# A change to a kernel

A Trainium2 kernel in Tile. Each change is traced through the code before it is run; then its result is given, and at the end why.

## The inputs

From the reference program:

~~~python
D_MODEL = 1024
BATCH = 1
SEQ = 512
DEPTH = 2
CTX_LEN = 256
GRID_W = 64
POOL_WIDTH = D_MODEL // 4
POOL_WINDOWS = (2, 4, 8, 16)
POOL_GROUP = POOL_WIDTH // len(POOL_WINDOWS)
SGU_WIDTH = D_MODEL // 4
SGU_HEADS = 4
SGU_HEAD_DIM = SGU_WIDTH // SGU_HEADS
SGU_CHUNK = 128
ATTN_WIDTH = D_MODEL - POOL_WIDTH - SGU_WIDTH
HEAD_DIM = 64
N_HEADS = ATTN_WIDTH // HEAD_DIM
N_KV_HEADS = 2
KV_GROUP = N_HEADS // N_KV_HEADS
KV_WIDTH = N_KV_HEADS * HEAD_DIM
Q_BLOCK = 128
ROPE_THETA = 10000.0
ROPE_AXIS_FREQS = HEAD_DIM // 4
MIX_WIDTH = POOL_WIDTH + SGU_WIDTH + ATTN_WIDTH
OFF_POOL = 0
OFF_U = OFF_POOL + POOL_WIDTH
OFF_V = OFF_U + SGU_WIDTH
OFF_Q = OFF_V + SGU_WIDTH
OFF_K = OFF_Q + ATTN_WIDTH
OFF_VAL = OFF_K + KV_WIDTH
IN_WIDTH = OFF_VAL + KV_WIDTH
N_EXPERTS = 16
EXPERT_FF = D_MODEL
EC_CAPACITY_FACTOR = 2
DN_ALPHA = (2 * DEPTH) ** 0.25
DN_BETA = (8 * DEPTH) ** -0.25
LN_EPS = 1e-6
kernel_name = "hybrid_pool_sgu_gqa_ec_moe_deepnorm"
~~~

The reference program's inputs, by name, type and shape:

~~~text
x: float32 [1, 512, 1024]
c: float32 [1, 1024]
ctx: float32 [1, 256, 1024]
c_ctx: float32 [1024]
w_mod: float32 [2, 1024, 6144]
b_mod: float32 [2, 6144]
w_in: float32 [2, 1024, 1536]
pool_w: float32 [2, 4, 64, 64]
pool_scale: float32 [2, 256]
sgu_g: float32 [2, 4, 64]
sgu_w: float32 [2, 4, 128, 128]
sgu_b: float32 [2, 4, 128]
q_g: float32 [2, 64]
k_g: float32 [2, 64]
w_out: float32 [2, 1024, 1024]
ln1_g: float32 [2, 1024]
ln1_b: float32 [2, 1024]
w_router: float32 [2, 1024, 16]
w1: float32 [2, 16, 1024, 1024]
w3: float32 [2, 16, 1024, 1024]
w2: float32 [2, 16, 1024, 1024]
ln2_g: float32 [2, 1024]
ln2_b: float32 [2, 1024]
~~~

## The kernel

This version passes the check below. Parts that the changes do not touch are left out, as marked.

~~~python
import math
from contextlib import ExitStack
import numpy as np
import concourse.bass as bass
import concourse.tile as tile
from concourse import mybir
F32 = mybir.dt.float32
F32R = mybir.dt.float32r
I32 = mybir.dt.int32
U32 = mybir.dt.uint32
AF = mybir.ActivationFunctionType
OP = mybir.AluOpType
AX = mybir.AxisListType
PSUM = bass.MemoryType.PSUM
D = 1024
KC = 8
S = 512
C = 256
LT, CT = 4, 2
DEPTH = 2
HD = 64
# ... lines 22 to 27 stand in the diff
GRID_W = 64
WINDOWS = (2, 4, 8, 16)
# ... lines 30 to 36 stand in the diff
        if next(gens[0], None):
            n -= 1
        else:
            gens.pop(0)
class Net:
    def __init__(self, tc, a, out):
        self.tc, self.nc, self.a, self.out = tc, tc.nc, a, out
        self.n = 0
# ... lines 45 to 56 left out
    def T(self, pool, shape, tag, dt=F32, bufs=None):
        self.n += 1
        return pool.tile(list(shape), dt, name=f"{tag}_{self.n}", tag=tag, bufs=bufs)
    def P(self, tag):
        return self.T(self.ps, self.banks[tag][1], tag, bufs=self.banks[tag][0])
    def psum(self, stack, **banks):
        self.banks = {t: (n, [128, 512 * b]) for t, (n, b) in banks.items()}
        self.ps = self.pool("ps", space=PSUM, stack=stack)
    def tap(self, name, ap):
        if name in self.a: self.nc.gpsimd.dma_start(self.a[name], ap)
    def load_half(self, name, *sel):
        src = self.a[name]
        for i in sel[:-2]:
            src = src[i]
# ... lines 71 to 76 left out
    def setup(self):
        nc, a, tc = self.nc, self.a, self.tc
        self.const = self.pool("const", side="left")
        self.small = self.pool("small", side="left")
        self.ring = self.pool("ring", side="left")
# ... lines 82 to 86 left out
        self.sil = load("cc", [128, KC, 32])
        self.ident = load("ident", [128, 128])
        nc.scalar.activation(self.sil, self.sil, AF.Silu)
        self.mh = self.T(cst, [128, 16], "mh")
        nc.vector.memset(self.mh, -0.5)
        self.bcol = self.T(cst, [128, DEPTH, 48], "bcol")
        nc.gpsimd.dma_start(self.bcol, a["b_cols"])
        self.selb = self.T(cst, [128, 2, 128], "selb")
# ... lines 95 to 105 stand in the diff
    def tokens(self, t, s):
        return t.rearrange("(t p h) f -> t p (h f)", p=128, h=(2, 4)[s])
    def mod_group(self, l, g, wm=None):
        nc, a = self.nc, self.a
        kind, half = divmod(g, 2)
        wm = wm or self.load_cols("w_mod", l, 512 * g)
        ps = self.P("bk")
        for k in range(KC):
            t = k % 4
            nc.tensor.matmul(ps[32 * t:32 * t + 32, :], self.sil[:, k, :], wm[k], start=k < 4, stop=k >= 4)
        if kind in (2, 5):
            part = self.T(self.small, [128, 512], "gpart", bufs=2)
            nc.scalar.activation(part, ps, AF.Copy)
            nc.gpsimd.dma_start(part[2:3, :], a["b_mod"][l:l + 1, g * 512:(g + 1) * 512])
            self.gpart[l, kind, half] = part
            return
        part = self.T(self.small, [128, 512], "mpart", bufs=1)
# ... lines 123 to 125 left out
        dst = self.cols[l, kind][:, 4 * half:4 * half + 4, :]
        pt = self.P("bk")
        for c in range(4):
            nc.tensor.transpose(pt[:, 128 * c:128 * c + 128], part[:, 128 * c:128 * c + 128], self.ident)
        nc.vector.tensor_reduce(
            dst, pt.rearrange("p (c t s) -> p c s t", t=4, s=32)[:, :, 0:2, :], axis=AX.X, op=OP.add)
        nc.vector.tensor_add(dst, dst, self.bcol[:, l, 4 * g:4 * g + 4, None].to_broadcast([128, 4, 2]))
        if kind in (1, 4):
            nc.vector.tensor_scalar(dst, dst, 1.0, None, op0=OP.add)
    def rstd(self, ss, n, scale, tag):
        nc = self.nc
        v = self.T(self.small, [128, n], tag + "v", bufs=4)
        nc.vector.tensor_scalar(v, ss, scale, EPS, op0=OP.mult, op1=OP.add)
        r = self.T(self.small, [128, n], tag + "r", bufs=4)
        nc.gpsimd.tensor_tensor(r, v, self.mh[:, :n], op=OP.pow)
        return r
    def normalized(self, src, dst, st=None):
        nc = self.nc
        if st is None:
# ... lines 145 to 156 stand in the diff
        nc.vector.tensor_sub(lo, src, hi.bitcast(F32))
    def mm3(self, ps, ahi, alo, bhi, blo, start, stop):
        nc = self.nc
        nc.tensor.matmul(ps, ahi, bhi, start=start, stop=False)
        nc.tensor.matmul(ps, ahi, blo, start=False, stop=False)
        nc.tensor.matmul(ps, alo, bhi, start=False, stop=stop)
    def mixer(self, l, xs, left, prev):
        nc, a = self.nc, self.a
        last = l == DEPTH - 1
        NT = LT + CT
        streams = [(0, 0, LT)] + ([] if last else [(1, LT, CT)])
        both = [(0, 0, LT), (1, LT, CT)]
# ... lines 169 to 176 left out
        def norm(t):
# ... lines 178 to 183 left out
        def half0(h):
            if h == 0:
                for t in range(LT):
                    fetch(t)
                for t in range(LT):
                    norm(t)
            if l == 0:
                self.mod_group(l, 2 + h)
            if h == 0:
                for t in range(LT, NT):
                    fetch(t)
            if l == 0:
                self.mod_group(l, h)
            if h == 0:
                for t in range(LT, NT):
# ... lines 199 to 204 stand in the diff
        hc = self.T(mx, [128, KC, 768], "cathi", F32R, bufs=1)
        hcl = self.T(mx, [128, KC, 768], "catlo", F32R, bufs=1)
        wl_stack = ExitStack()
        wl = self.pool("wl", side=self.A, stack=wl_stack)
        at_stack = ExitStack()
        def columns(k):
            if k == 4:
                half0(1)
            for s, t0, n in both:
                ps = self.P("bk")
                for i in range(n):
                    nc.tensor.transpose(ps[:, 128 * i:128 * i + 128], xh[t0 + i][:, 128 * k:128 * k + 128], self.ident)
                full = self.T(pre, [128, 512], "full", bufs=4)
                f, c = full[:, :128 * n], slice(128 * t0, 128 * (t0 + n))
# ... lines 219 to 222 left out
        def project(g, raw, prepare, evacuate):
            toks = list(range(NT)) if (g == 0 or not last) else list(range(LT))
# ... lines 225 to 251 left out
        at = {}
# ... lines 253 to 265 left out
        def keys():
# ... lines 267 to 286 left out
            for h in range(2):
                src = o4[:, :, h, None, :].to_broadcast([128, NT, 2, 64])
# ... lines 289 to 291 left out
            for h in range(2):
                for x in range(2):
                    for s, t0, n in both:
                        pt = self.P("bk")
# ... lines 296 to 300 left out
        def plain(dst):
            def evacuate(t, ps, n):
                n = n if isinstance(n, slice) else slice(0, n)
                src = ps[:, :n.stop - n.start]
# ... lines 305 to 309 left out
        def pooling(s, t0, n):
            for cch in range(2):
                ps = self.P("bk")
                for i in range(n):
                    src = [(i, 0 if i == 0 else (2 if i == n - 1 else 1))]
# ... lines 315 to 333 left out
        def pooled(s, t0, n):
            for cch in range(2):
                src = Z0[:, t0:t0 + n, 256 + 128 * cch:384 + 128 * cch]
# ... lines 337 to 341 left out
        def gating(s, t0, n):
# ... lines 343 to 368 left out
            for h in range(4):
                ps = self.P("bk")
# ... lines 371 to 375 left out
            cols = slice(128 * t0, 128 * (t0 + n))
            for cch in range(2):
                pt = self.P("bk")
# ... lines 379 to 383 left out
        def queries(t, qT, zq):
# ... lines 385 to 410 left out
            yield True
            q = self.T(pool, [128, 2, 512], "qT", F32R, bufs=LT if last else NT)
            for b in range(2):
                pt = self.P("bk")
                for c in range(4):
                    nc.tensor.transpose(pt[:, 128 * c:128 * c + 128],
                                        qq[:, 4 * b + c].rearrange("p x d -> p (x d)"), self.ident)
                plain(q)(b, pt, 512)
                yield True
            qT[t] = q.rearrange("p b (h q) -> p (b h) q", q=128)
        early = [keys()]
        def ahead(k):
            step(early, 5)
# ... lines 424 to 429 stand in the diff
            self.mod_group(*m)
        raw1 = self.load_cols("w_in", l, 1, 0)
        def evac1(t, ps, n):
            if "zq" not in at:
                step(early, 100)
                at["zq"] = self.T(pool, [128, NT, 512], "zq", bufs=1)
            plain(at["zq"])(t, ps, n)
        project(1, raw1, lambda k: step(early, 1), evac1)
        zq = at["zq"]
        ge = at["ge"] = self.T(pool, [128, NT, 512], "x12")
        band = at["band"] = self.T(pool, [128, 4, 5, 128], "y12")
        nc.gpsimd.dma_start(band, a["band"])
        for m in others[1:3]:
# ... lines 443 to 450 left out
        def mods(m):
# ... lines 452 to 454 left out
        for st in streams:
# ... lines 456 to 467 left out
    def attention(self, l, at, qT, put, back, tiles):
# ... lines 469 to 497 left out
        def exps(i):
# ... lines 499 to 501 left out
            for m, (j, h) in enumerate(hs):
                nc.scalar.activation(pbuf[:, i % 3, nk * m:nk * m + nk], sp[:, nk * m:nk * m + nk], AF.Exp,
                                     bias=nm[:, m:m + 1], scale=QK_SCALE, accum_out=zs[t][:, j, h:h + 1])
        def turns(i):
# ... lines 506 to 509 left out
            for b0 in range(0, n, 512):
                b1 = min(n, b0 + 512)
                pt = self.P("bk")
# ... lines 513 to 537 left out
        def scales(t):
            rz = self.T(self.small, [128, 4, 2], "arz", bufs=2)
            nc.vector.reciprocal(rz, zs[t])
            pt = self.P("bk")
# ... lines 542 to 572 left out
    def at_tiles(self, l, at_stack):
        nc, a = self.nc, self.a
        NT = LT + CT
        pool = self.pool("at", side=self.B, stack=at_stack)
        at = {"pool": pool}
# ... lines 578 to 596 left out
    def output(self, l, hc, hcl, streams, keep, ex):
        nc, a = self.nc, self.a
        last = l == DEPTH - 1
        toks = list(range(LT if last else LT + CT))
        oh_stack = ExitStack()
        oh = self.pool("oh", side=self.A, stack=oh_stack)
        op_stack = ExitStack()
        op = self.pool("op", side=self.B, stack=op_stack)
        parts = {}
        def ready(half):
            raw = self.load_cols("w_out", l, 512 * half)
            for k in range(KC):
                whi = self.T(op, [128, 512], "whi", F32R, bufs=8)
                wlo = self.T(op, [128, 512], "wlo", F32R, bufs=8)
                self.split(raw[k], whi, wlo)
# ... lines 612 to 617 stand in the diff
            for half in range(2):
                ps = self.P("bk")
                nc.tensor.matmul(ps, self.selb[:, s, :], self.gpart[l, 2, half], start=True, stop=True)
                nc.scalar.activation(gb[:, 512 * half:512 * half + 512], ps, AF.Copy)
# ... lines 622 to 632 stand in the diff
        lb = self.T(oh, [128, D], "lb")
        nc.gpsimd.dma_start(lb, a["ln"][l, 1:2].to_broadcast([128, D]))
        wr = self.T(oh, [128, KC, 32], "wr")
        nc.gpsimd.dma_start(wr, a["w_router"][l])
        logits = [self.T(self.small, [128, n, NE], f"rl{s}", bufs=1) for s, t0, n in streams]
        sh2, sc2 = self.cols[l, 3], self.cols[l, 4]
        stats = {t: self.T(oh, [128, 2, 6], f"ost{t}") for t in toks}
        def product(half, t):
            ps = self.P("s2")[:, :512] if half and t % 2 else self.P("bk")
            tk = slice(128 * t, 128 * t + 128)
            for k in range(KC):
                whi, wlo = parts[half, k]
                self.mm3(ps, hc[:, k, tk], hcl[:, k, tk], whi, wlo, k == 0, k == KC - 1)
            s = 0 if t < LT else 1
            hs = slice(512 * half, 512 * half + 512)
            tmp = self.T(op, [128, 512], "otmp", bufs=2)
            nc.vector.tensor_mul(tmp, ps, g1[s][:, hs])
            nc.vector.scalar_tensor_tensor(res[t][:, hs], res[t][:, hs], ALPHA, tmp, op0=OP.mult, op1=OP.add)
            nc.vector.bn_stats(stats[t][:, half], res[t][:, hs])
        n2s, h2s, pls = {}, {}, {}
        def norm(t):
            s, i = (0, t) if t < LT else (1, t - LT)
            self.normalized(res[t], res[t], stats[t])
# ... lines 656 to 664 stand in the diff
            for b in range(2):
                pt = self.P("bk")
                for c in range(4):
                    k = 4 * b + c
                    nc.tensor.transpose(pt[:, 128 * c:128 * c + 128], n2s[t][:, 128 * k:128 * k + 128], self.ident)
                for c in range(4):
                    k = 4 * b + c
                    pin = pt[:, 128 * c:128 * c + 128]
                    if c != 3:
                        nc.scalar.activation(h2T[:, k, :], pin, AF.Identity, bias=sh2[:, k, s:s + 1],
                                             scale=sc2[:, k, s:s + 1])
                    else:
# ... lines 677 to 683 stand in the diff
            for k in range(KC):
                c = k % 4
                nc.tensor.matmul(pl[32 * c:32 * c + 32, :128], wr[:, k, :], h2s[t][:, k, :], start=k < 4, stop=k >= 4)
            part = self.T(oh, [128, 128], "lpart", bufs=2)
            nc.scalar.activation(part, pl[:, :128], AF.Copy)
            pt = self.P("po")
            nc.tensor.transpose(pt[:, :128], part, self.ident)
            nc.vector.tensor_reduce(logits[s][:, i, :],
                                    pt[:, :128].rearrange("p (t e) -> p e t", e=32)[:, 0:NE, :],
                                    axis=AX.X, op=OP.add)
        for t in toks:
            product(0, t)
# ... lines 696 to 712 stand in the diff
            if m < nt:
                product(1, m)
                if m == nt - 1:
                    op_stack.close()
                    self.ring2 = self.pool("ring2", side=self.B, stack=ex)
                norm(m)
                if m == 2:
                    gates2()
            if m >= LAG and m - LAG < nt:
                turn(m - LAG)
# ... lines 723 to 736 stand in the diff
        rep = 128 // cap
        mx = self.T(self.small, [128, n], f"rm{s}", bufs=1)
        nc.vector.tensor_reduce(mx, lgt, axis=AX.X, op=OP.max)
        nc.vector.tensor_sub(lgt, lgt, mx[:, :, None].to_broadcast([128, n, NE]))
        nc.scalar.activation(lgt, lgt, AF.Exp)
        sm = self.T(self.small, [128, n], f"rs{s}", bufs=1)
        nc.vector.tensor_reduce(sm, lgt, axis=AX.X, op=OP.add)
        nc.vector.reciprocal(sm, sm)
        nc.vector.tensor_mul(lgt, lgt, sm[:, :, None].to_broadcast([128, n, NE]))
        pa = self.P(bank)
        for i in range(n):
            nc.tensor.transpose(pa[:NE, 128 * i:128 * i + 128], lgt[:, i, :], self.ident)
        cur = self.T(keep, [128, 512], "aff", bufs=2)[:NE]
        nc.vector.tensor_copy(cur[:, :N], pa[:NE, :N])
        yield True
        vals = self.T(self.small, [NE, rep, cap], f"rv{s}", bufs=1)
        idx = self.T(self.small, [NE, cap], f"ri{s}", U32, bufs=1)
        idf = self.T(self.small, [NE, rep, cap], f"rf{s}", bufs=1)
        for r in range(cap // 8):
            v8 = vals[:, 0, 8 * r:8 * r + 8]
            nc.vector.max(v8, cur[:, :N])
            nc.vector.max_index(idx[:, 8 * r:8 * r + 8], v8, cur[:, :N])
            if r < cap // 8 - 1:
                nxt = self.T(keep, [128, 512], "aff", bufs=2)[:NE]
                nc.vector.match_replace(nxt[:, :N], v8, cur[:, :N], -1.0)
                cur = nxt
            yield True
        for q in range(rep):
            nc.vector.tensor_copy(idf[:, q, :], idx)
            if q:
                nc.scalar.activation(vals[:, q, :], vals[:, 0, :], AF.Copy)
        pi = self.P(bank)
# ... lines 769 to 820 stand in the diff
                xg[e, s] = self.T(wk, [128, 1024 // reps[s]], f"xg{s}", bufs=3)
# ... lines 822 to 838 stand in the diff
                    ks = slice(nb * r, nb * r + nb)
                    nc.vector.tensor_mul(o[:, r], pv[:, r], sc2[:, ks, s:s + 1].to_broadcast([128, nb, cap]))
                nc.gpsimd.tensor_add(xT[e, s], xT[e, s], sh2[:, :, s:s + 1].to_broadcast([128, KC, cap]))
        def first(e, w, ids, middle=None):
            for s in ids:
                if s == 0:
                    h1[e, 0] = self.P("h")
                else:
                    c = self.P("c13")
                    h1[e, 1], h3[e, 1] = c[:, :256], c[:, 256:]
            product(w, {s: h1[e, s] for s in ids}, {s: xT[e, s] for s in ids}, middle)
            for s in ids:
                hid[e, s] = self.T(wk, [128, 1024 // reps[s]], f"hid{s}", bufs=2)
                nc.scalar.activation(hid[e, s], h1[e, s], AF.Silu)
        def third(e, w, ids):
            if 0 in ids:
                h3[e, 0] = self.P("h")
            product(w, {s: h3[e, s] for s in ids}, {s: xT[e, s] for s in ids})
            for s in ids:
# ... lines 858 to 872 stand in the diff
            for s in ids:
                rows, gates = route[s]
                y = self.T(wk, [128, 1024 // reps[s]], f"y{s}", bufs=2)
                nc.vector.scalar_tensor_tensor(y, ys[s], gates[:, e:e + 1], g2[s], op0=OP.mult, op1=OP.mult)
                nc.gpsimd.indirect_dma_start(
                    out=self.acc[l, s], out_offset=bass.IndirectOffsetOnAxis(ap=rows[:, e:e + 1], axis=0),
                    in_=y, in_offset=None, compute_op=OP.add)
        gather(0, ids[:1])
        gather(1, ids[:1])
        w1, w3, w2 = [weights(n, 0) for n in ("w1", "w3", "w2")]
        step(self.late, 1)
        inputs(0, ids[:1])
        step(self.late, 2)
        first(0, w1, ids[:1])
# ... lines 887 to 895 left out
        for e in range(1, NE + 1):
# ... lines 897 to 905 left out
            if e < NE:
                third(e, weights("w3", e), ids)
    def run(self):
        nc, a = self.nc, self.a
        self.cols, self.gpart = {}, {}
        self.setup()
        xs, prev = None, ExitStack()
        pm = ExitStack()
        self.psum(pm, **MIXER)
        for l in range(DEPTH):
            last = l == DEPTH - 1
            self.l = l
            self.A, self.B = ("left", "right") if l % 2 == 0 else ("right", "left")
            left, keep_stack = ExitStack(), ExitStack()
# ... lines 920 to 944 stand in the diff
            for s, t, i in toks:
                ms[t] = self.T(fin, [128, D], f"m{t}")
                nc.sync.dma_start(ms[t], self.tokens(self.acc[l, s], s)[i])
            lg = self.T(fin, [128, D], "lg")
            nc.scalar.dma_start(lg, a["ln"][l, 2:3].to_broadcast([128, D]))
            lb = self.T(fin, [128, D], "lb")
            nc.scalar.dma_start(lb, a["ln"][l, 3:4].to_broadcast([128, D]))
            xs = {}
            for s, t, i in toks:
                x = xs[t] = ms[t]
                self.normalized(x, x)
# ... lines 956 to 970 stand in the diff
def shape_constants():
    f = np.float32
    t = np.arange(S)
    inv = (f(10000.0) ** (-np.arange(16, dtype=f) / f(16))).astype(f)
    ang = np.concatenate([(t // GRID_W).astype(f)[:, None] * inv, (t % GRID_W).astype(f)[:, None] * inv], axis=1)
    cos, sin = np.cos(ang).astype(f), np.sin(ang).astype(f)
    rope = np.stack([np.concatenate([cos, cos], 1), np.concatenate([-sin, sin], 1)])
    rope = np.ascontiguousarray(rope.reshape(2, LT, 128, 64).transpose(2, 0, 1, 3))
    band = np.zeros((128, 4, 5, 128), f)
    L = 384
    for g, w in enumerate(WINDOWS):
        m = np.zeros((L, L), f)
# ... lines 983 to 986 left out
        band[:, g, 0] = m[0:128, 0:128]
        band[:, g, 1] = m[128:256, 128:256]
        band[:, g, 2] = m[256:384, 256:384]
        band[:, g, 3] = m[0:128, 128:256]
        band[:, g, 4] = m[256:384, 128:256]
    selb = np.zeros((128, 2, 128), f)
    for s in range(2):
# ... lines 994 to 1000 stand in the diff
    o["x"] = i["x"][0]
    o["ctx"] = i["ctx"][0]
    cc = np.zeros((128, KC, 32), f)
    cc[:, :, 0] = i["c"][0].reshape(KC, 128).T
    cc[:, :, 1] = i["c_ctx"].reshape(KC, 128).T
    o["cc"] = cc
    o["w_mod"], o["b_mod"] = i["w_mod"], i["b_mod"]
    o["b_cols"] = i["b_mod"].reshape(DEPTH, 48, 128).transpose(2, 0, 1)
    w = i["w_in"]
    q = [w[:, :, 768 + 64 * h:832 + 64 * h] for h in HEAD_ORDER]
    g0 = np.concatenate([w[:, :, 1280:1536], w[:, :, 0:256]], 2)
    o["w_in"] = np.stack([g0, np.concatenate(q, 2), w[:, :, 256:768]], 1)
    wo = i["w_out"]
    o["w_out"] = np.concatenate([wo[:, :512]] + [wo[:, 512 + 64 * h:576 + 64 * h] for h in HEAD_ORDER], 1)
# ... lines 1015 to 1045 left out
~~~

## The check

Each version is built for the chip and then run in the instruction-level simulator with its race detector on. The run must end, and the outputs must be finite and agree with the reference within bounds. A version can fail by a data race, a semaphore race, a deadlock, NaN or inf, wrong values, a read of memory that it has not written, or a refusal by the build. The simulator fills memory that was never written with NaN and refuses most reads of bytes that still belong to an earlier tile. Tile gives a tile its slot at its first write; tiles of one tag take their slots in the order in which the code first writes them, while other ready work may be reordered; a deadlock over slots is found when the kernel is built.

## Change 1, to the kernel above

~~~diff
--- before.py
+++ after.py
@@ -22,6 +22,7 @@
 NE = 16
 FF = 1024
 CAPL, CAPC = 64, 32
+CAPS, REPS = (CAPL, CAPC), (2, 4)
 EPS = 1e-6
 ALPHA = float((2 * DEPTH) ** 0.25)
 QK_SCALE = HD ** -0.5
@@ -30,7 +31,9 @@
 HEAD_ORDER = (0, 4, 1, 5, 2, 6, 3, 7)
 MIXER = {"s2": (2, 2), "po": (1, 1), "bk": (3, 1)}
 RING = 4
-RING2, RING3 = (6, 7), (8, 9)
+ORD = -1
+SPARE = 2
+RING2, RING3 = (6, 4), (8, 6)
 LAG = 2
 def step(gens, n=1):
     while n and gens:
@@ -95,11 +98,10 @@
         nc.gpsimd.dma_start(self.selb, a["selb"])
         self.part = self.T(cst, [128, 2], "partcols")
         nc.gpsimd.dma_start(self.part, a["partcols"])
-        self.xbuf = tc.dram_tile([S, D], F32, name="xbuf")
-        self.cbuf = tc.dram_tile([C, D], F32, name="cbuf")
+        self.xbuf = tc.dram_tile([S + C, D], F32, name="xbuf")
         self.tab, self.acc = {}, {}
         for l in range(DEPTH):
-            for s in range(1 if l == DEPTH - 1 else 2):
+            for s in range(0 if l == DEPTH - 1 else 2):
                 n, rep = ((LT, 2), (CT, 4))[s]
                 self.tab[l, s] = tc.dram_tile([128 * n * rep, D // rep], F32, name=f"tab{l}{s}")
                 self.acc[l, s] = tc.dram_tile([128 * n * rep, D // rep], F32, name=f"acc{l}{s}")
@@ -145,12 +147,17 @@
             st = self.T(self.small, [128, 2, 6], "lnst", bufs=4)
             for c in range(2):
                 nc.vector.bn_stats(st[:, c], src[:, 512 * c:512 * c + 512])
+        m, r = self.moments(st)
+        nc.scalar.activation(dst, src, AF.Identity, bias=self.shift(m, r), scale=r)
+    def moments(self, st):
+        nc = self.nc
         mv = self.T(self.small, [128, 2], "lnmv", bufs=4)
         nc.vector.bn_aggr(mv, st)
-        r = self.rstd(mv[:, 1:2], 1, 1.0, "ln")
+        return mv[:, 0:1], self.rstd(mv[:, 1:2], 1, 1.0, "ln")
+    def shift(self, m, r):
         nb = self.T(self.small, [128, 1], "lnnb", bufs=4)
-        nc.vector.scalar_tensor_tensor(nb, mv[:, 0:1], -1.0, r, op0=OP.mult, op1=OP.mult)
-        nc.scalar.activation(dst, src, AF.Identity, bias=nb, scale=r)
+        self.nc.vector.scalar_tensor_tensor(nb, m, -1.0, r, op0=OP.mult, op1=OP.mult)
+        return nb
     def split(self, src, hi, lo):
         nc = self.nc
         nc.scalar.activation(hi, src, AF.Copy)
@@ -199,6 +206,9 @@
                     norm(t)
             for k, w in enumerate(self.load_half("w_in", l, 0, 0, h)):
                 raw0[4 * h + k] = w
+            if h == 1 and l > 0:
+                for t in range(NT):
+                    nc.sync.dma_start(self.xbuf[128 * t:128 * t + 128], xs[t])
         half0(0)
         sh1, sc1 = self.cols[l, 0], self.cols[l, 1]
         mx = self.pool("mx", side=self.A, stack=left)
@@ -424,6 +434,8 @@
         others = []
         if l == 0:
             others = [(l, g) for g in (4, 5, 6, 7, 8, 9)]
+        else:
+            others = self.spare
         if not last:
             others += [(l + 1, g) for g in (2, 0, 3, 1)]
         for m in others[:1]:
@@ -612,6 +624,9 @@
                 parts[half, k] = whi, wlo
         ns = len(streams)
         ready(0)
+        if last:
+            self.iota = self.T(keep, [128, S], "iota")
+            nc.gpsimd.dma_start(self.iota, a["iota"].to_broadcast([128, S]))
         g1 = []
         for s in range(ns):
             gb = self.T(op, [128, D], f"g1{s}")
@@ -622,11 +637,10 @@
             g1.append(gb)
         res = {}
         for t in toks:
-            res[t] = self.T(oh, [128, D], f"res{t}")
-            if t < LT:
-                src = (a["x"] if l == 0 else self.xbuf)[128 * t:128 * t + 128]
-            else:
-                src = (a["ctx"] if l == 0 else self.cbuf)[128 * (t - LT):128 * (t - LT) + 128]
+            res[t] = self.T(keep if last else oh, [128, D], f"res{t}")
+            src = self.xbuf[128 * t:128 * t + 128]
+            if l == 0:
+                src = a["x"][128 * t:128 * t + 128] if t < LT else a["ctx"][128 * (t - LT):128 * (t - LT) + 128]
             nc.gpsimd.dma_start(res[t], src)
         lg = self.T(oh, [128, D], "lg")
         nc.gpsimd.dma_start(lg, a["ln"][l, 0:1].to_broadcast([128, D]))
@@ -656,9 +670,10 @@
             nc.gpsimd.tensor_mul(res[t], res[t], lg)
             nc.vector.tensor_add(res[t], res[t], lb)
             self.tap(f"res{l}_{t}", res[t])
-            n2 = n2s[t] = self.T(oh, [128, D], "nn", bufs=3)
+            n2 = n2s[t] = self.T(keep, [128, D], f"nn{t}") if last else self.T(oh, [128, D], "nn", bufs=3)
             self.normalized(res[t], n2)
-            nc.gpsimd.dma_start(self.tokens(self.tab[l, s], s)[i], n2)
+            if not last:
+                nc.gpsimd.dma_start(self.tokens(self.tab[l, s], s)[i], n2)
         def turn(t):
             s, i = (0, t) if t < LT else (1, t - LT)
             h2T = h2s[t] = self.T(oh, [128, KC, 128], "h2T", bufs=2)
@@ -677,7 +692,8 @@
                         nc.vector.tensor_scalar(h2T[:, k, :], pin, sc2[:, k, s:s + 1], sh2[:, k, s:s + 1],
                                                 op0=OP.mult, op1=OP.add)
             nc.scalar.activation(res[t], res[t], AF.Copy, scale=ALPHA)
-            nc.gpsimd.dma_start(self.tokens(self.acc[l, s], s)[i], res[t])
+            if not last:
+                nc.gpsimd.dma_start(self.tokens(self.acc[l, s], s)[i], res[t])
         def score(t):
             s, i = (0, t) if t < LT else (1, t - LT)
             pl = self.P("po")
@@ -696,17 +712,19 @@
         ready(1)
         for g in (10, 11):
             self.mod_group(l, g)
-        g2 = [self.T(keep, [128, 512 >> s], f"g2{s}") for s in range(ns)]
+        g2 = [self.T(keep, [128, 512 >> s], f"g2{i}") for i, s in enumerate((0, 0) if last else range(ns))]
         def gates2():
-            for s in range(ns):
+            for i, g in enumerate(g2):
+                s, flip = (0, i) if last else (i, 0)
                 ps = self.P("bk")
                 rep, n = (2, 4)[s], (512, 256)[s]
                 w = 128 // rep
                 for r in range(rep):
-                    nc.tensor.matmul(ps[w * r:w * r + w, :n], self.selb[:, s, :w],
+                    o = w * (rep - 1 - r if flip else r)
+                    nc.tensor.matmul(ps[o:o + w, :n], self.selb[:, s, :w],
                                      self.gpart[l, 5, n * r // 512][:, n * r % 512:n * r % 512 + n],
                                      start=True, stop=True)
-                nc.scalar.activation(g2[s], ps[:, :n], AF.Copy)
+                nc.scalar.activation(g, ps[:, :n], AF.Copy)
         route, routers = {}, []
         nt = len(toks)
         for m in range(nt + LAG + 1):
@@ -723,14 +741,14 @@
             if m > LAG:
                 score(m - LAG - 1)
             if m == LT + LAG:
-                routers.append(self.router(keep, logits[0], LT, 0, route, "bk"))
+                routers.append(self.router(keep, logits[0], LT, 0, route, "bk", last))
                 step(routers)
             step(routers, 2)
         step(routers, 100)
         self.late = [] if last else [self.router(keep, logits[1], CT, 1, route, "tr")]
         oh_stack.close()
-        return route, g2
-    def router(self, keep, lgt, n, s, route, bank):
+        return route, g2, n2s, res
+    def router(self, keep, lgt, n, s, route, bank, pairs=False):
         nc = self.nc
         N = 128 * n
         cap = CAPL if s == 0 else CAPC
@@ -769,52 +787,198 @@
         nc.tensor.matmul(pi[:, :NE], idf.rearrange("e r c -> e (r c)"), self.ident[:NE, :NE], start=True, stop=True)
         nc.tensor.matmul(pi[:, NE:2 * NE], vals.rearrange("e r c -> e (r c)"), self.ident[:NE, :NE],
                          start=True, stop=True)
-        rows = self.T(keep, [128, NE], f"rows{s}", I32)
-        nc.vector.tensor_scalar(rows, pi[:, :NE], float(rep), self.part[:, s:s + 1], op0=OP.mult, op1=OP.add)
+        if pairs:
+            rows = self.T(keep, [128, 2, NE // 2], "slots")
+            for r in range(2):
+                p = slice(64 * r, 64 * r + 64)
+                for x in range(2):
+                    nc.vector.tensor_copy(rows[p, x], pi[p, (r + x) % 2:NE:2])
+        else:
+            rows = self.T(keep, [128, NE], f"rows{s}", I32)
+            nc.vector.tensor_scalar(rows, pi[:, :NE], float(rep), self.part[:, s:s + 1], op0=OP.mult, op1=OP.add)
         gates = self.T(keep, [128, NE], f"gates{s}")
         nc.vector.tensor_copy(gates, pi[:, NE:2 * NE])
         route[s] = rows, gates
-        self.tap(f"rows{self.l}{s}", rows)
+        if not pairs: self.tap(f"rows{self.l}{s}", rows)
         self.tap(f"gates{self.l}{s}", gates)
-    def experts(self, l, route, streams, g2):
+    def weight_stream(self, l, hold):
         nc, a = self.nc, self.a
-        both = len(streams) == 2
-        ids = [s for s, _, _ in streams]
-        caps, reps = (CAPL, CAPC), (2, 4)
-        sh2, sc2 = self.cols[l, 3], self.cols[l, 4]
-        wk = self.wk
         rings = [(self.ring, "ring", RING), (self.ring2, "ring2", RING2[l]), (self.ring3, "ring3", RING3[l])]
         turns = [r for r in rings for _ in range(r[2])]
         count = [0]
-        def wtile():
-            pool, tag, n = turns[count[0] % len(turns)]
-            t = self.T(pool, [128, 2048], tag, bufs=n)
-            if both and count[0] == RING + RING2[l]:
-                nc.gpsimd.memset(t[:1, :1], 0.0)
-            count[0] += 1
-            return t.rearrange("p (k f) -> p k f", f=1024)
         def weights(name, e):
             res = []
             for q in range(4):
-                w = wtile()
+                pool, tag, n = turns[count[0] % len(turns)]
+                t = self.T(pool, [128, 2048], tag, bufs=n)
+                if hold and count[0] == RING + RING2[l]:
+                    hold(t)
+                count[0] += 1
+                w = t.rearrange("p (k f) -> p k f", f=1024)
                 nc.sync.dma_start(w, a[name][l, e, 256 * q:256 * q + 256].rearrange("(k p) f -> p k f", p=128))
                 res += [w[:, 0], w[:, 1]]
             return res
-        def product(w, outs, stat, middle=None):
-            steps = []
-            for q in range(5):
-                if q < 4 and 0 in outs:
-                    steps += [(0, 2 * q), (0, 2 * q + 1)]
-                if q > 0 and 1 in outs:
-                    steps += [(1, 2 * q - 2), (1, 2 * q - 1)]
-            for m, (s, k) in enumerate(steps):
-                if m == len(steps) // 2 and middle:
-                    middle()
-                cap, rep = caps[s], reps[s]
-                n = 1024 // rep
-                for t in range(rep):
-                    nc.tensor.matmul(outs[s][cap * t:cap * t + cap, :], stat[s][:, k, :],
-                                     w[k][:, n * t:n * t + n], start=k == 0, stop=k == KC - 1)
+        return weights
+    def product(self, w, outs, stat, middle=None, flip=False, between=()):
+        steps = []
+        for q in range(5):
+            if q < 4 and 0 in outs:
+                steps += [(0, 2 * q), (0, 2 * q + 1)]
+            if q > 0 and 1 in outs:
+                steps += [(1, 2 * q - 2), (1, 2 * q - 1)]
+        for m, (s, k) in enumerate(steps):
+            if m == len(steps) // 2 and middle:
+                middle()
+            cap, rep = CAPS[s], REPS[s]
+            n = 1024 // rep
+            for t in range(rep):
+                o = cap * (rep - 1 - t if flip else t)
+                self.nc.tensor.matmul(outs[s][o:o + cap, :], stat[s][:, k, :], w[k][:, n * t:n * t + n],
+                                      start=k == 0, stop=k == KC - 1)
+            step(between)
+    def turned(self, s, src):
+        n = 1024 // REPS[s]
+        pt = self.P("tr")
+        for b in range(n // 128):
+            self.nc.tensor.transpose(pt[:, 128 * b:128 * b + 128], src[:, 128 * b:128 * b + 128], self.ident)
+        return pt[:, :n].rearrange("p (b r c) -> p r b c", r=REPS[s], c=CAPS[s])
+    def hidden(self, s, hid):
+        nc = self.nc
+        pv = self.turned(s, hid)
+        hT = self.T(self.wk, [128, KC, CAPS[s]], f"hT{s}", bufs=2)
+        o = hT.rearrange("p (r b) c -> p r b c", b=8 // REPS[s])
+        for r in range(REPS[s]):
+            if r % 2:
+                nc.scalar.activation(o[:, r], pv[:, r], AF.Copy)
+            else:
+                nc.vector.tensor_copy(o[:, r], pv[:, r])
+        return hT
+    def experts_last(self, l, route, g2, rows, acc):
+        nc = self.nc
+        idx, gates = route[0]
+        sh2, sc2 = self.cols[l, 3], self.cols[l, 4]
+        wk = self.wk
+        weights = self.weight_stream(l, None)
+        oh, ohT, xT, hid, hT, ys = {}, {}, {}, {}, {}, {}
+        def select(j):
+            for x in range(2):
+                oh[j, x] = self.T(wk, [128, S], f"pick{x}", bufs=2)
+                nc.vector.tensor_scalar(oh[j, x], self.iota, idx[:, x, j:j + 1], None, op0=OP.is_equal)
+            pt = self.P("tr")
+            for t in range(LT):
+                nc.tensor.transpose(pt[:, 128 * t:128 * t + 128], oh[j, 0][:, 128 * t:128 * t + 128], self.ident)
+            ohT[j] = self.T(wk, [128, S], "pickT", bufs=1)
+            nc.scalar.activation(ohT[j], pt, AF.Copy)
+        def gather(j):
+            xT[j] = self.T(wk, [128, KC, 128], "xT", bufs=2)
+            for b in range(2):
+                pt = self.P("tr")
+                for c in range(4):
+                    k = 4 * b + c
+                    for t in range(LT):
+                        nc.tensor.matmul(pt[:, 128 * c:128 * c + 128], rows[t][:, 128 * k:128 * k + 128],
+                                         ohT[j][:, 128 * t:128 * t + 128], start=t == 0, stop=t == LT - 1)
+                for c in range(4):
+                    k = 4 * b + c
+                    pin = pt[:, 128 * c:128 * c + 128]
+                    if c % 2:
+                        nc.scalar.activation(xT[j][:, k, :], pin, AF.Identity, bias=sh2[:, k, 0:1],
+                                             scale=sc2[:, k, 0:1])
+                    else:
+                        nc.vector.tensor_scalar(xT[j][:, k, :], pin, sc2[:, k, 0:1], sh2[:, k, 0:1],
+                                                op0=OP.mult, op1=OP.add)
+        def stat(e):
+            return {0: xT[e // 2][:, :, 64 * (e % 2):64 * (e % 2) + 64]}
+        def first(e, middle):
+            h1 = self.P("h")
+            self.product(weights("w1", e), {0: h1}, stat(e), middle)
+            hid[e] = self.T(wk, [128, 512], "hid", bufs=2)
+            nc.scalar.activation(hid[e], h1, AF.Silu)
+        def third(e):
+            h3 = self.P("h")
+            self.product(weights("w3", e), {0: h3}, stat(e))
+            nc.vector.tensor_mul(hid[e], hid[e], h3)
+        def second(e, between=()):
+            j, odd = divmod(e, 2)
+            y = self.P("y")
+            self.product(weights("w2", e), {0: y}, {0: hT.pop(e)}, None, odd, between)
+            if not odd:
+                ys[j] = self.T(wk, [128, 2, 512], "y", bufs=2)
+            for r in range(2):
+                p = slice(64 * r, 64 * r + 64)
+                nc.vector.scalar_tensor_tensor(ys[j][p, (r + odd) % 2, :], y[p], gates[p, e:e + 1], g2[odd][p],
+                                               op0=OP.mult, op1=OP.mult)
+        def scatter(j):
+            for t in range(LT):
+                for h in range(2):
+                    pt = self.P("sc")
+                    nc.tensor.matmul(pt, oh[j, h][:, 128 * t:128 * t + 128], ys[j][:, h, :], start=True, stop=True)
+                    c = slice(512 * h, 512 * h + 512)
+                    nc.vector.tensor_add(acc[t][:, c], acc[t][:, c], pt)
+        final, norm = {}, {}
+        def base():
+            for m, tag in enumerate(("sc", "sc", "h", "h", "tr", "tr", "bk", "y")):
+                t, h = divmod(m, 2)
+                final[t, h] = self.P(tag)
+                nc.tensor.matmul(final[t, h], self.ident, acc[t][:, 512 * h:512 * h + 512], start=True, stop=False)
+                yield True
+        def total(t):
+            j = NE // 2 - 1
+            st = self.T(self.small, [128, 2, 6], "lnst", bufs=4)
+            for h in range(2):
+                nc.tensor.matmul(final[t, h], oh[j, h][:, 128 * t:128 * t + 128], ys[j][:, h, :],
+                                 start=False, stop=True)
+                nc.vector.bn_stats(st[:, h], final[t, h])
+            m, r = self.moments(st)
+            yield True
+            nb = self.shift(m, r)
+            for h in range(2):
+                nc.scalar.activation(acc[t][:, 512 * h:512 * h + 512], final[t, h], AF.Identity, bias=nb, scale=r)
+            yield True
+            halves = [slice(0, 512), slice(512, 1024)]
+            for h, c in enumerate(halves):
+                (nc.gpsimd if h or t % 2 else nc.vector).tensor_mul(acc[t][:, c], acc[t][:, c], norm["g"][:, c])
+            yield True
+            for c in halves:
+                nc.vector.tensor_add(acc[t][:, c], acc[t][:, c], norm["b"][:, c])
+                nc.sync.dma_start(self.out[128 * t:128 * t + 128, c], acc[t][:, c])
+            self.tap(f"x{l}_{t}", acc[t])
+            yield True
+        def turn(e):
+            hT[e] = self.hidden(0, hid.pop(e))
+        select(0)
+        gather(0)
+        for e in range(NE + 1):
+            if e < NE:
+                first(e, (lambda: turn(e - 1)) if e else None)
+            else:
+                turn(e - 1)
+            if e:
+                second(e - 1, [base()] if e == NE else ())
+            if e == NE:
+                stages = [total(t) for t in range(LT)]
+                for m in range(LT + 3):
+                    for g in stages[max(0, m - 3):m + 1][::ORD]:
+                        next(g)
+            elif e and e % 2 == 0:
+                scatter(e // 2 - 1)
+            if e == NE - 1:
+                for n, tag, i in (("g", "xT", 2), ("b", "y", 3)):
+                    norm[n] = self.T(wk, [128, D], tag, bufs=2)
+                    nc.gpsimd.dma_start(norm[n], self.a["ln"][l, i:i + 1].to_broadcast([128, D]))
+            if e % 2 == 0 and e + 2 < NE:
+                select(e // 2 + 1)
+            if e % 2 and e + 1 < NE:
+                gather((e + 1) // 2)
+            if e < NE:
+                third(e)
+    def experts(self, l, route, streams, g2):
+        nc = self.nc
+        ids = [s for s, _, _ in streams]
+        caps, reps = CAPS, REPS
+        sh2, sc2 = self.cols[l, 3], self.cols[l, 4]
+        wk = self.wk
+        weights, product = self.weight_stream(l, lambda t: nc.gpsimd.memset(t[:1, :1], 0.0)), self.product
         xg, xT, hid, hT, h1, h3 = {}, {}, {}, {}, {}, {}
         def gather(e, ids):
             for s in ids:
@@ -822,17 +986,11 @@
                 nc.gpsimd.indirect_dma_start(
                     out=xg[e, s], out_offset=None, in_=self.tab[l, s],
                     in_offset=bass.IndirectOffsetOnAxis(ap=route[s][0][:, e:e + 1], axis=0))
-        def turn(e, s, src):
-            n = 1024 // reps[s]
-            pt = self.P("tr")
-            for b in range(n // 128):
-                nc.tensor.transpose(pt[:, 128 * b:128 * b + 128], src[:, 128 * b:128 * b + 128], self.ident)
-            return pt[:, :n].rearrange("p (b r c) -> p r b c", r=reps[s], c=caps[s])
         def inputs(e, ids):
             for s in ids:
                 cap, rep = caps[s], reps[s]
                 nb = 8 // rep
-                pv = turn(e, s, xg.pop((e, s)))
+                pv = self.turned(s, xg.pop((e, s)))
                 xT[e, s] = self.T(wk, [128, KC, cap], f"xT{s}", bufs=2)
                 o = xT[e, s].rearrange("p (r b) c -> p r b c", b=nb)
                 for r in range(rep):
@@ -858,15 +1016,7 @@
                 nc.vector.tensor_mul(hid[e, s], hid[e, s], h3[e, s])
         def hidden(e):
             for s in ids:
-                pv = turn(e, s, hid.pop((e, s)))
-                nb = 8 // reps[s]
-                hT[e, s] = self.T(wk, [128, KC, caps[s]], f"hT{s}", bufs=2)
-                o = hT[e, s].rearrange("p (r b) c -> p r b c", b=nb)
-                for r in range(reps[s]):
-                    if r % 2:
-                        nc.scalar.activation(o[:, r], pv[:, r], AF.Copy)
-                    else:
-                        nc.vector.tensor_copy(o[:, r], pv[:, r])
+                hT[e, s] = self.hidden(s, hid.pop((e, s)))
         def second(e, w):
             ys = {s: self.P("yc" if s else "y")[:, :1024 // reps[s]] for s in ids}
             product(w, ys, {s: hT[e, s] for s in ids})
@@ -920,25 +1070,30 @@
             hc, hcl, streams = self.mixer(l, xs, left, prev)
             keep = self.pool("keep", side=self.B, stack=keep_stack)
             ex = ExitStack()
-            route, g2 = self.output(l, hc, hcl, streams, keep, ex)
+            route, g2, rows, acc = self.output(l, hc, hcl, streams, keep, ex)
             left.close()
             pm.close()
             pm = ExitStack()
             if last:
-                self.psum(pm, h=(3, 1), y=(2, 1), tr=(3, 1))
+                self.psum(pm, h=(2, 1), bk=(1, 1), y=(1, 1), tr=(2, 1), sc=(2, 1))
             else:
                 self.psum(pm, h=(3, 1), c13=(1, 1), y=(1, 1), yc=(1, 1), tr=(2, 1))
             self.wk = self.pool("wk", side=self.A, stack=ex)
             self.ring3 = self.pool("ring3", side=self.A, stack=ex)
             with self.tc.manual_schedule():
-                self.experts(l, route, streams, g2)
+                if last:
+                    self.experts_last(l, route, g2, rows, acc)
+                else:
+                    self.experts(l, route, streams, g2)
             ex.close()
             keep_stack.close()
             pm.close()
+            if last:
+                break
             pm, prev = ExitStack(), ExitStack()
             self.psum(pm, **MIXER)
             fin = self.pool("fin", side=self.A, stack=prev)
-            mods = [] if last else [(l + 1, g) for g in (4, 5, 6, 7, 8, 9)]
+            mods = [(l + 1, g) for g in (4, 5, 6, 7, 8, 9)]
             wm = [self.load_cols("w_mod", l, 512 * g) for l, g in mods[:2]]
             ms = {}
             toks = [(s, t, t - t0) for s, t0, n in streams for t in range(t0, t0 + n)]
@@ -956,15 +1111,9 @@
                 nc.gpsimd.tensor_mul(x, x, lg)
                 nc.vector.tensor_add(x, x, lb)
                 self.tap(f"x{l}_{t}", x)
-                if last:
-                    nc.sync.dma_start(self.out[128 * t:128 * t + 128], x)
-                if mods:
+                if len(mods) > SPARE:
                     self.mod_group(*mods.pop(0), wm.pop(0) if wm else None)
-            if not last:
-                for s, t, i in toks:
-                    nc.sync.dma_start((self.xbuf if s == 0 else self.cbuf)[128 * i:128 * i + 128], xs[t])
-        pm.close()
-        prev.close()
+            self.spare = mods
         self.es.close()
 def body(tc, a, out):
     Net(tc, a, out).run()
@@ -994,7 +1143,8 @@
         selb[s::32, s] = 1.0
         selb[2, s] = 1.0
     part = np.stack([np.arange(128) // CAPL, np.arange(128) // CAPC], 1).astype(f)
-    return {"rope": rope, "band": band, "selb": selb, "partcols": part, "ident": np.eye(128, dtype=f)}
+    return {"rope": rope, "band": band, "selb": selb, "partcols": part, "ident": np.eye(128, dtype=f),
+            "iota": np.arange(S, dtype=f)[None]}
 def layouts(i):
     f = np.float32
     o = shape_constants()
~~~

### Trace

1. The hunks, in order.
   - Constants: `CAPS`, `REPS`, `ORD`, `SPARE`; `RING2`/`RING3` for layer 1 fall from 7 and 9 to 4 and 6.
   - `setup`: one `xbuf` of 768 rows; `tab`/`acc` for layer 0 only.
   - `normalized` is split into `moments` and `shift`.
   - `half0(1)` stores `xs` to `xbuf` in layer 1; `others = self.spare`.
   - `output`: `iota`, `res`, `nn{t}` go to `keep` in the last layer; two layer-1 `g2` tiles, one flipped.
   - `router`: `pairs` gives float `slots`.
   - `weight_stream`, `product`, `turned`, `hidden` become methods.
   - `experts_last`: gather and scatter become one-hot matmuls; PSUM tags h2, bk1, y1, tr2, sc2.
   - `run`: break after the last experts; four of six mod groups run there. Inputs gain `iota`.

2. Space in layer 1's experts, per partition. Before: `ring` 32, `g2` and `aff` 6, `ring2` 56, `wk` 6+4+4+4+4 = 22, `ring3` 72: 188 KiB. After: `ring` 32; `keep` holds `res` 16, `nn` 16, `iota` 2, `g2` 4, `aff` 4 = 42; `ring2` 32; `wk` holds pick 8, pickT 2, xT 8, hid 4, hT0 4, y 8 = 34; `ring3` 48: again 188 KiB. `slots` takes 64 bytes, as `rows` did. In `output`, layer 1 has 38 KiB of `res`, `nn`, `iota`, `g2` against 39 in layer 0, and one `g1` instead of two. No overflow appears. PSUM is 2+1+1+2+2 = 8 banks.

3. Router indices. `pi[64r+c, e]` is slot c of expert e. `rows[p, x] <- pi[p, (r + x) % 2:NE:2]` gives eight columns. For x=0 partitions 0-63 hold expert 2j and 64-127 hold 2j+1; for x=1 they are swapped. Indices are below 512, exact in fp32. The copy is on VectorE from PSUM, which is allowed. Token order: `pa` holds token 128i+p, and `iota` counts 0 to 511, so `rows[t]` covers exactly the tokens that `oh[..][:, 128t:]` names.

4. Gather. `oh[j, 0]` is [128 slots, 512 tokens]; four transposes fill one `tr` bank and `ohT` holds tokens on partitions. Each `pt[:, 128c...]` sums over t=0..3 of `rows[t].T @ ohT`: features by slots. Does `start` of c=1 damage c=0? By the Trainium skill's PSUM page, `first_mm` clears bits over the whole bank, not data; group c=0 has already had its last matmul, so nothing remains to add. `stat(e)` takes the expert's 64 columns. Modulation comes after selection, as in `inputs`.

5. Products and scatter. For e odd, `o = cap * (rep - 1 - t)` puts output half 1 on partitions 0-63 and half 0 on 64-127. `ys[j][p, (r + odd) % 2]`: even, r=0 to slot 0, r=1 to slot 1; odd, r=0 (half 1) to slot 1, r=1 (half 0) to slot 0. So `ys[:,0]` is even expert above, odd below, matching `oh[j,0]`; `ys[:,1]` is odd above, even below, matching `oh[j,1]`. All four cells of `ys` are written before `scatter(j)`. `g2[1]`, filled with `flip`, has half 1 on 0-63, matching the odd `y`. `gates` is replicated over both halves.

6. Slots by tag, by hand.
   - pick (2): `select(1)` at e=0; `select(2)` at e=2, after `scatter(0)`; last `select(7)` at e=12 after `scatter(5)`.
   - pickT (1): `gather(1)` at e=1 reads before `select(2)` at e=2.
   - xT (2): `gather(2)` at e=3 replaces xT[0], last used in `third(1)`. `norm["g"]` at e=15 replaces xT[6], last used in `third(13)`.
   - y in SBUF (2): `second(14)` at e=15 writes ys[7]; `norm["b"]` then takes ys[6], released by `scatter(6)` at e=14.
   - hid (2): `turn(e-1)` in the middle precedes hid[e].
   None of these needs a later release on its own queue.

7. The tail. `base` has tags sc, sc, h, h, tr, tr, bk, y. `product` has eight steps for stream 0, and `step(between)` runs after each, so all eight finals are opened. The eighth, `final[3, 1]`, takes the single `y` bank, while `second(15)`'s `y` is read only afterwards, by `scalar_tensor_tensor`. Is that a cycle? `final[3,1]` is the last matmul of `second(15)`; every product matmul into `y` precedes it on TensorE. The VectorE reads need only those matmuls, `gates`, `g2[1]` and ys[7], already allocated. So TensorE waits on VectorE, and VectorE waits on nothing behind that matmul. With per-engine order there is no cycle. A builder that takes slots strictly in global code order would find one; `manual_schedule` is not printed, so this stays a residual risk.

8. The other finals: sc slots come from `scatter(6)`, whose adds are before; h slots from h1[15], read by the Silu in `first(15)`, and h3[15], consumed by `third(15)`; tr slots after `turn(15)`; bk is unused until then. Each final is opened with `start=True` on a full bank, then closed by `total`. Between them no other matmul enters its bank, so the bits stay set and `stop` adds. `acc` as the moving operand carries ALPHA·res plus pairs 0 to 6; pair 7 is added in `total`. The in-place write of `acc[t]` follows its read by tracked dependency.

9. The stages: m runs 0 to 6; generator t is advanced at m=t..t+3, exactly its four yields, so no `StopIteration`. lnst, lnmv, lnnb have four slots for four tiles. GpSimd multiplies touch only SBUF `acc` and `norm`; PSUM is read by VectorE and ScalarE. Both halves of every row go to `out`.

10. `xbuf`. In layer 1 six stores cover rows 0-767, and `output` loads 0-511 later; the DRAM tile is tracked. Are `xs` tiles still live and unnormalized at `half0(1)`? The lines of `fetch`, `norm` and the place where `prev` closes are left out. Nothing printed overwrites `xs` in layer 1, but this is not closed by a printed line.

11. `spare`. Of six groups the loop over six tokens runs while more than two remain, leaving (1,8) and (1,9). `others[:1]` and `others[1:3]` take both. They fill cols[1,4], read first in `output`; groups 10 and 11 run in `output` as before. Breaking after `pm.close()` leaves no open layer pools among those printed.

12. The weight stream: `hold` is passed only for layer 0, where `both` was true; the count compared is the same 4+6 = 10. `turned` and `hidden` keep the former views, with `hT0`/`hT1` tags unchanged.

13. Weighing: the index algebra, slots, banks and space close. The riskiest new access is `final[3, 1]` on the one `y` bank, closed by the VectorE reads depending only on earlier matmuls. A slot deadlock there ranks first among residual risks, then the unseen lifetime of `xs`. The forecast is a pass.

Verdict before the run: it passes the check (chance of passing: 72 in 100).

### Result

The version passed the check.

## Why change 1 passed

A near version deadlocked:

~~~text
DeadlockException: Deadlock detected!
Tile g20_1811_9811 (needed by I-9978, InstActivation from kernel.py::721) is waiting for a slot of tag 'g20' of pool 'keep1739' (bufs=1); all of that tag's slots are held by g20_1810_9810.
Tile ring_1938_10399 (needed by I-10400, InstDMACopy from kernel.py::811) is waiting for a slot of tag 'ring' of pool 'ring3' (bufs=4); all of that tag's slots are held by ring_1914_10298, ring_1915_10300, ring_1916_10302, ring_1917_10304.
If the tiles on a line above must be live at the same time, raise bufs= for their tag or give some of them another tag.
  line 1152, in kernel: with tile.TileContext(nc) as tc:
~~~

From that version to this one (the hunks that bear on the fault; 12 others are left out):

~~~diff
--- before.py
+++ after.py
@@ -707,5 +713,5 @@
         for g in (10, 11):
             self.mod_group(l, g)
-        g2 = [self.T(keep, [128, 512 >> s], f"g2{s}") for s in ((0, 0) if last else range(ns))]
+        g2 = [self.T(keep, [128, 512 >> s], f"g2{i}") for i, s in enumerate((0, 0) if last else range(ns))]
         def gates2():
             for i, g in enumerate(g2):
~~~

The place most easily broken is the pair of layer-1 `g2` tiles. Both are [128, 512], live in pool `keep` with one slot per tag, and are read until the last experts: `second` takes `g2[odd]`, so even experts read one and odd experts the other. Both must therefore live at once. The line that keeps this right is `f"g2{i}" for i, s in enumerate((0, 0) if last else range(ns))`, which yields tags `g20` and `g21`.

The near version wrote `f"g2{s}" for s in ((0, 0) if last else range(ns))`, giving `g20` twice. Its message says exactly this: tile `g20_1811_9811`, needed by an `InstActivation`, waits for the one slot held by `g20_1810_9810`. The activation is the second trip of `gates2`. The holder's reads come in `second`, behind that ScalarE instruction, so its slot cannot come free. The waiting weight load of tag `ring` is likely a consequence: `ring` has four slots, and the stalled experts never release them.

The deciding rule, that tiles of one tag share `bufs` slots, is stated by the message; the code supplies the two live tiles. The near version stopped at `g20` and twelve of its hunks are not printed, so its run says nothing about the `y` bank.

On a chip. No chip run of this version is shown, and a pass in the simulator leaves that open.

The trace in hindsight. The forecast was right. Step 7 decided most of it: `final[3, 1]` waits on the VectorE reads of `y`, which wait only on earlier matmuls, and the pass settles that doubt. The gap is in step 6, whose slots by tag omit `g2`; step 2 counts its 4 KiB without asking whether the two tiles have two tags, which is where the near version stopped. Step 10 left the lifetime of `xs` open on left-out lines, and step 11's closing of `prev` also rests on them; the passing run shows no fault in either.

To carry over. When a change makes a list of tiles from repeated values, expand the tag string for each element and check that tiles live together get different tags or enough `bufs`.
